# A change to a kernel

A Trainium2 kernel in Tile. Each change is traced through the code before it is run; then its result is given, and at the end why.

## The inputs

From the reference program:

~~~python
D_MODEL = 1024
BATCH = 1
SEQ = 256
DEPTH = 4
DEC_BATCH = 8
DEC_SEQ = 1
PAST_LEN = 2048
PAGE_SIZE = 128
N_MIXERS = 3
N_A = (DEPTH + 2) // 3
N_B = (DEPTH + 1) // 3
N_C = DEPTH // 3
CONV_A_W = 3
POOL_WINDOWS = (2, 4, 8, 16)
N_POOL_GROUPS = len(POOL_WINDOWS)
POOL_GROUP = D_MODEL // N_POOL_GROUPS
POOL_HIST = max(POOL_WINDOWS) - 1
CONV_C_W = 31
C_INNER = D_MODEL
MLP_HIDDEN = 4 * D_MODEL
EPS = 1e-6
kernel_name = "hybrid_conv_pool_conformer_decoder_step"
_first_inputs = setup_inputs
_narrow_inputs = setup_inputs
~~~

The reference program's inputs, by name, type and shape:

~~~text
x_prompt: float32 [1, 256, 1024]
x_sample: float32 [8, 1, 1024]
state_conv_a: float32 [2, 8, 2, 1024]
state_pool: float32 [1, 8, 15, 1024]
state_conv_c: float32 [1, 8, 30, 1024]
norm_mix_g: float32 [4, 1024]
norm_mlp_g: float32 [4, 1024]
norm_final_g: float32 [1024]
a_w_in: float32 [2, 1024, 3072]
a_conv_w: float32 [2, 3, 1024]
a_w_out: float32 [2, 1024, 1024]
b_w_group: float32 [1, 4, 256, 256]
b_scale: float32 [1, 1024]
c_w_pw1: float32 [1, 1024, 2048]
c_b_pw1: float32 [1, 2048]
c_conv_w: float32 [1, 31, 1024]
c_conv_b: float32 [1, 1024]
c_ln_g: float32 [1, 1024]
c_ln_b: float32 [1, 1024]
c_w_pw2: float32 [1, 1024, 1024]
c_b_pw2: float32 [1, 1024]
mlp_w1: float32 [4, 1024, 4096]
mlp_w2: float32 [4, 4096, 1024]
~~~

## The kernel

This version passes the check below. Parts that the changes do not touch are left out, as marked.

~~~python
from contextlib import ExitStack
import concourse.bass as bass
import concourse.tile as tile
from concourse import mybir
from concourse._compat import with_exitstack
from concourse.masks import make_identity
F32 = mybir.dt.float32
F32R = mybir.dt.float32r
AF = mybir.ActivationFunctionType
ALU = mybir.AluOpType
D = 1024
NB = D // 128
SEQ = 256
DB = 8
T = SEQ + DB
EPS = 1e-6
HID = 4096
RING = 5
STAGE = 3
EARLY = 10
@with_exitstack
def decoder_trunk(ctx: ExitStack, tc: tile.TileContext, i, o):
    nc = tc.nc
    P = 128
    const = ctx.enter_context(tc.tile_pool(name="const", bufs=1))
    wst = ctx.enter_context(tc.tile_pool(name="wst", bufs=STAGE))
    wsp = ctx.enter_context(tc.tile_pool(name="wsp", bufs=RING))
    act = ctx.enter_context(tc.tile_pool(name="act", bufs=1))
    tmp = ctx.enter_context(tc.tile_pool(name="tmp", bufs=2))
    io = ctx.enter_context(tc.tile_pool(name="io", bufs=2))
    pmm = ctx.enter_context(tc.tile_pool(name="pmm", bufs=6, space=bass.MemoryType.PSUM))
    pst = ctx.enter_context(tc.tile_pool(name="pst", bufs=1, space=bass.MemoryType.PSUM))
    ptp = ctx.enter_context(tc.tile_pool(name="ptp", bufs=1, space=bass.MemoryType.PSUM))
    ctx.enter_context(tc.manual_schedule())
    ident = const.tile([P, P], F32, name="ident")
    ones = const.tile([P, P], F32, name="ones")
    scratch = const.tile([P, 1], F32, name="scratch")
    def unit(w, r0, c0):
        return w[r0:r0 + 1024, c0:c0 + 256].rearrange("(k p) c -> p k c", p=P)
    units = []
    def mixer_units(layer):
        kind = layer % 3
        if kind == 0:
            w, wo = i["a_w_in"][layer // 3], i["a_w_out"][layer // 3]
            for j in range(4):
                for part in (1, 2, 0):
                    units.append(unit(w, 0, part * D + j * 256))
            for j in range(4):
                units.append(unit(wo, 0, j * 256))
        elif kind == 1:
            units.append(i["b_w_group"][0].rearrange("g (k p) e -> p (g k) e", p=P))
        else:
            for j in range(4):
                for part in (1, 0):
                    units.append(unit(i["c_w_pw1"][0], 0, part * D + j * 256))
            for j in range(4):
                units.append(unit(i["c_w_pw2"][0], 0, j * 256))
    def mlp_units(layer):
        for h in range(2):
            for j in range(8):
                units.append(unit(i["mlp_w1"][layer], 0, h * 2048 + j * 256))
            for j in range(4):
                for g in range(2):
                    units.append(unit(i["mlp_w2"][layer], h * 2048 + g * 1024, j * 256))
    for layer in range(4):
        mixer_units(layer)
# ... lines 67 to 74 left out
    def load_to(n):
        while nxt_load[0] < min(n, len(units)):
            u = nxt_load[0]
            t = wst.tile([P, 8, 256], F32, tag="wst", name="wst")
            if u == 0:
                nc.sync.dma_start(out=t[:, 0:4], in_=units[u][:, 0:4])
                load_xin(1)
                nc.sync.dma_start(out=t[:, 4:8], in_=units[u][:, 4:8])
            else:
                nc.sync.dma_start(out=t, in_=units[u])
            staged[u] = t
            nxt_load[0] += 1
    def split_to(n):
        while nxt_split[0] < min(n, len(units)):
            u = nxt_split[0]
            nxt_split[0] += 1
            background.extend((u, k) for k in range(0, 8, 2))
    def piece(u, k):
        if k == 0:
            load_to(u + STAGE)
            split[u] = (
                wsp.tile([P, 8, 256], F32R, tag="whi", name="whi"),
                wsp.tile([P, 8, 256], F32R, tag="wlo", name="wlo"),
# ... lines 98 to 103 left out
        if k == 6:
            staged.pop(u)
    def pump(n, more=True):
        n += min(n, max(0, len(background) - 4)) * more
        for _ in range(min(n, len(background))):
            piece(*background.pop(0))
    def next_unit(begun=False):
        u = taken[0]
        taken[0] += 1
        while background and background[0][0] <= u and not begun:
            piece(*background.pop(0))
        split.pop(u - 1, None)
        return split[u]
    def done_units():
        split_to(taken[0] + RING)
    tails = []
    def tick():
        while tails:
            tails.pop(0)()
    later = []
    lag = [0]
    def run_later(n):
        for _ in range(min(n, len(later))):
            later.pop(0)()
    def mm(ps, w, c, k, xh, xl, n, first, last):
        hi, lo = w
        s = slice(c * P, (c + 1) * P)
        nc.tensor.matmul(ps[:, :n], hi[:, k, s], xh[:, :n], start=first, stop=False)
        nc.tensor.matmul(ps[:, :n], hi[:, k, s], xl[:, :n], start=False, stop=False)
        nc.tensor.matmul(ps[:, :n], lo[:, k, s], xh[:, :n], start=False, stop=last)
    def psum():
        return pmm.tile([P, 512], F32, tag="mm", name="mm")
    nc.gpsimd.memset(ones, 1.0)
    make_identity(nc, ident)
    xin = wsp.tile([P, 2, D], F32, tag="whi", name="xin")
    early = wsp.tile([P, 2, D], F32, tag="wlo", name="early")
    xs, sta = early[:DB, 0], early[:32, 1]
    vrows = io.tile([P, 5, P], F32, tag="io", name="vrows")
    pv = const.tile([P, 424], F32, name="pv")
    def load_xin(h):
        s = slice(h * 512, (h + 1) * 512)
        nc.sync.dma_start(out=xin[:, :, s], in_=i["x_prompt"][0, :, s].rearrange("(b p) d -> p b d", p=P))
    def load_vec(slot, r0, v):
        nc.sync.dma_start(out=vrows[r0:r0 + v.shape[0], slot, :], in_=v)
    def rows(ap):
        return ap.rearrange("l (k p) -> (l k) p", p=P)
# ... lines 150 to 162 left out
    nc.sync.dma_start(out=sta, in_=i["state_conv_a"].rearrange("l b t d -> (l b t) d"))
    V0 = {"mix": 0, "acw": 32, "mlp": 80, "fin": 112, "bsc": 120, "bpw1": 128, "cb": 144, "lng": 152, "lnb": 160,
          "bpw2": 168, "ccw": 176}
    def col(name, k):
        c = V0[name] + k
        return pv[:, c:c + 1]
    def vectors(slots):
        ps, c0 = psum(), slots[0][2]
        for slot, n, c in slots:
            nc.tensor.transpose(ps[:, c - c0:c - c0 + n], vrows[0:n, slot, :], ident[:n, :n])
        nc.vector.tensor_copy(out=pv[:, c0:c + n], in_=ps[:, 0:c - c0 + n])
    xall = act.tile([P, NB, T], F32, name="xall")
    x = [xall[:, k, :] for k in range(NB)]
    xh = [act.tile([P, T + DB], F32R, name=f"xh{k}") for k in range(NB)]
    xl = [act.tile([P, T + DB], F32R, name=f"xl{k}") for k in range(NB)]
    acc = act.tile([P, T], F32, name="acc")
    r = act.tile([P, T], F32, name="r")
    r2 = act.tile([P, T], F32, name="r2")
    def split_x(src, g, h, l):
        if g is None:
            nc.scalar.copy(h, src)
            tails.append(
                lambda: nc.vector.tensor_tensor(out=l, in0=src, in1=h.bitcast(F32), op=ALU.subtract)
            )
        else:
            nc.scalar.activation(h, src, AF.Copy, scale=g)
            tails.append(
                lambda: nc.vector.scalar_tensor_tensor(
                    out=l, in0=src, scalar=g, in1=h.bitcast(F32), op0=ALU.mult, op1=ALU.subtract
                )
            )
    def add_square(k):
        if k == 0:
            nc.scalar.activation(acc, x[k], AF.Square)
        else:
            sq = tmp.tile([P, T], F32, tag="sq", name="sq")
            nc.scalar.activation(sq, x[k], AF.Square)
            nc.gpsimd.tensor_tensor(out=acc, in0=acc, in1=sq, op=ALU.add)
    def x_ready(k, g):
        split_x(x[k], g(k), xh[k][:, :T], xl[k][:, :T])
        add_square(k)
    def rsqrt(v, s, out):
        nc.scalar.activation(s, v, AF.Sqrt)
        nc.vector.reciprocal(out, s)
        nc.vector.tensor_tensor(out=s, in0=out, in1=out, op=ALU.mult)
        nc.vector.scalar_tensor_tensor(out=s, in0=s, scalar=-0.5, in1=v, op0=ALU.mult, op1=ALU.mult)
        nc.vector.scalar_tensor_tensor(out=out, in0=s, scalar=1.5, in1=out, op0=ALU.add, op1=ALU.mult)
    def mean(out, sums):
        nc.vector.tensor_scalar(out=out, in0=sums, scalar1=1.0 / D, scalar2=EPS, op0=ALU.mult, op1=ALU.add)
    def root_table():
        nc.scalar.activation(scratch, ones[:, 0:1], AF.Sqrt)
    def root_tiles(n):
        return (
            tmp.tile([P, n], F32, tag="rv", name="rv", bufs=1),
            tmp.tile([P, n], F32, tag="rs", name="rs", bufs=1),
        )
    def stat_chain():
        ss = pst.tile([P, T], F32, tag="st", name="st")
        nc.tensor.matmul(ss, ones, acc, start=True, stop=True)
        v, s = root_tiles(T)
        mean(v, ss)
        rsqrt(v, s, r)
    def opening_unit(uh, ul, parts=None):
        w = next_unit(parts is not None)
        pss = [psum(), psum()]
        for k in range(NB):
            if parts:
                parts(k)
            elif k == NB - 1:
                tick()
            for c in range(2):
                mm(pss[c], w, c, k, uh[k], ul[k], T, k == 0, k == NB - 1)
        done_units()
        return pss
    def behind(evac, c, ps, flush=False, splits=2):
        if len(later) > lag[0]:
            run_later(1)
        rest = evac(c, ps)
        if flush:
            rest()
            tick()
            pump(splits, False)
        else:
            pump(splits)
            tick()
            rest()
    def blocks(uh, ul, evac, flush=False):
        w = next_unit()
        for c in range(2):
            ps = psum()
            for k in range(NB):
                mm(ps, w, c, k, uh[k], ul[k], T, k == 0, k == NB - 1)
            if c == 1:
                done_units()
            behind(evac, c, ps, flush and c == 1)
    def ahead(uh, ul, between, within):
        w = next_unit()
        pss = [psum(), psum()]
        for c in range(2):
            for k in range(NB):
                if c == 1 and k == 2:
                    within()
                mm(pss[c], w, c, k, uh[k], ul[k], T, k == 0, k == NB - 1)
            if c == 0:
                between()
        done_units()
        return pss
    def opened(pss, evac):
        for c in range(2):
            behind(evac, c, pss[c])
    def wave(n, uh, ul, before, late=0, pss=None):
        ws = [next_unit() for _ in range(n)]
        pss = pss or [psum() for _ in range(2 * n)]
        for k in range(NB):
            before(k)
            for lows in (False, True):
                for j, ps in enumerate(pss):
                    (hi, lo), s = ws[j // 2], slice(j % 2 * P, (j % 2 + 1) * P)
                    if lows:
                        nc.tensor.matmul(ps[:, :T], hi[:, k, s], ul[k][:, :T], start=False, stop=k == NB - 1)
                    else:
                        nc.tensor.matmul(ps[:, :T], hi[:, k, s], uh[k][:, :T], start=k == 0, stop=False)
                        nc.tensor.matmul(ps[:, :T], lo[:, k, s], uh[k][:, :T], start=False, stop=False)
        for j in range(2 * n - late, 2 * n):
            pss.append(psum())
            for k in range(NB):
                mm(pss[j], ws[j // 2], j % 2, k, uh[k], ul[k], T, k == 0, k == NB - 1)
        done_units()
        return pss
    def load_x(k):
        ps = psum()
# ... lines 294 to 306 left out
    apre = [const.tile([P, NB, DB], F32, name=f"apre{l}") for l in range(2)]
    cpre = const.tile([P, NB, DB], F32, name="cpre")
    held = {}
    def prepare_a():
        st = sta
        ps = psum()
        for k in range(NB):
            nc.tensor.transpose(ps[:, k * 32:(k + 1) * 32], st[:, k * P:(k + 1) * P], ident[:32, :32])
        sa = tmp.tile([P, NB, 2, DB, 2], F32, tag="sa", name="sa", bufs=1)
        nc.vector.tensor_copy(out=sa.rearrange("p k l b t -> p (k l b t)"), in_=ps[:, :256])
        for l in range(2):
            part = tmp.tile([P, NB, DB], F32, tag="sp", name="sp", bufs=1)
# ... lines 319 to 323 left out
    def selector(name, n, skip, width):
        t = const.tile([n * width, n], F32, name=name)
        nc.gpsimd.memset(t, 1.0)
        nc.gpsimd.affine_select(
            out=t, in_=t, compare_op=ALU.is_ge, fill=0.0, base=-skip, pattern=[[-width, n]], channel_multiplier=1
        )
        nc.gpsimd.affine_select(
            out=t, in_=t, compare_op=ALU.is_ge, fill=0.0, base=width - 1, pattern=[[width, n]], channel_multiplier=-1
        )
        return t
    band = {}
    def pool_bands(g):
        if g == 0:
            band["steps"] = band_steps()
        band["steps"][g]()
    def band_steps():
        edge = const.tile([P, 15], F32, name="edge")
# ... lines 341 to 344 left out
        count = const.tile([P, 15], F32, name="count")
# ... lines 346 to 352 left out
        def build(g):
            win = 2 << g
            t = tmp.tile([P, T], F32, tag="sa", name="bnd", bufs=1)
# ... lines 356 to 376 left out
        def rounded(g):
            t = band[g]
            band[g] = act.tile([P, T], F32R, tag=f"gs{g}", name=f"band{g}")
            nc.scalar.copy(band[g], t)
        def step(g):
            def run():
                if g > 0:
                    rounded(g - 1)
                if g < 4:
                    build(g)
            return run
        return [step(g) for g in range(5)]
    def load_b():
        held["b"] = io.tile([120, D], F32, tag="io", name="stb")
        nc.sync.dma_start(out=held["b"], in_=i["state_pool"][0].rearrange("b t d -> (b t) d"))
        held["sel"] = [selector(f"selb{g}", DB, 16 - (2 << g), 15) for g in range(4)]
    def prepare_b():
        st, sel = held.pop("b"), held.pop("sel")
        ps = psum()
        for k in range(NB):
            nc.tensor.matmul(ps[:, k * DB:(k + 1) * DB], st[:, k * P:(k + 1) * P], sel[k // 2], start=True, stop=True)
        bpre = tmp.tile([P, NB, DB], F32, tag="sp", name="bpre", bufs=1)
        nc.vector.tensor_copy(out=bpre.rearrange("p k b -> p (k b)"), in_=ps[:, :64])
        for k in range(NB):
            split_x(bpre[:, k, :], None, xh[k][:, T:], xl[k][:, T:])
        tick()
    def load_c(h):
        if h == 0:
            held["w"] = io.tile([120, D], F32, tag="io", name="wrow")
            for b in range(4):
                nc.sync.dma_start(out=held["w"][30 * b:30 * b + 30, :], in_=i["c_conv_w"][0, 0:30, :])
            held["sel"] = selector("selc", 4, 0, 30)
        st = io.tile([120, D], F32, tag="io", name="stc")
        nc.sync.dma_start(out=st, in_=i["state_conv_c"][0, 4 * h:4 * h + 4].rearrange("b t d -> (b t) d"))
        held["c"] = st
    def prepare_c(h):
        st = held.pop("c")
        nc.gpsimd.tensor_tensor(out=st, in0=st, in1=held["w"], op=ALU.mult)
        def sums():
            ps = psum()
            for k in range(NB):
                nc.tensor.matmul(
                    ps[:, k * 4:(k + 1) * 4], st[:, k * P:(k + 1) * P], held["sel"], start=True, stop=True
                )
            nc.vector.tensor_copy(
                out=cpre[:, :, 4 * h:4 * h + 4], in_=ps[:, :32].rearrange("p (k b) -> p k b", k=NB)
            )
        later.append(sums)
    class RowsOut:
        def __init__(self, finish, scale=None):
            self.finish, self.scale = finish, scale
        def put(self, k, src):
            if k == 0:
                self.t = io.tile([P, D], F32, tag="io", name="rows")
            if k % 4 == 0:
                self.ps = ptp.tile([P, 512], F32, tag="tp", name="tp")
            c = (k % 4) * P
            nc.tensor.transpose(self.ps[:, c:c + P], src, ident)
            if k % 4 == 3:
                dst = self.t[:, (k - 3) * P:(k + 1) * P]
                if self.scale is None:
                    nc.scalar.copy(dst, self.ps)
                else:
                    nc.scalar.activation(dst, self.ps, AF.Copy, scale=self.scale)
            if k == NB - 1:
                self.finish(self.t)
    def add_x(k, ps, ready, bias=None):
        if bias is None:
            nc.vector.tensor_tensor(out=x[k], in0=ps[:, :T], in1=x[k], op=ALU.add)
        else:
            nc.vector.scalar_tensor_tensor(
                out=x[k], in0=ps[:, :T], scalar=bias, in1=x[k], op0=ALU.add, op1=ALU.add
            )
        return lambda: ready(k)
    def hidden(n):
        return (
            [act.tile([P, T], F32R, tag=f"uh{m}", name=f"uh{m}") for m in range(n)],
            [act.tile([P, T], F32R, tag=f"ul{m}", name=f"ul{m}") for m in range(n)],
        )
    def mixer_a(l, ready, parts=None, extra=None):
        uh, ul = hidden(NB)
        def finish(t):
            nc.gpsimd.dma_start(out=o["new_conv_a_prompt"][l, 0], in_=t[118:120, :])
            nc.gpsimd.dma_start(out=o["new_conv_a_sample"][l, :, 1, :], in_=t[120:128, :])
        out_rows = RowsOut(finish)
        cs, zs, chs = {}, {}, {}
        def evac_c(e, ps):
            t1 = tmp.tile([P, T], F32, tag="t1", name="t1")
            nc.vector.tensor_tensor(out=t1, in0=ps[:, :T], in1=r2, op=ALU.mult)
            cs[e] = t1
            return lambda: None
        def evac_h(e, ps):
            ch = tmp.tile([P, 2 + T], F32, tag="ch", name="ch", bufs=3)
            nc.gpsimd.memset(ch[:, 0:2], 0.0)
            nc.vector.tensor_tensor(out=ch[:, 2:2 + T], in0=ps[:, :T], in1=cs.pop(e), op=ALU.mult)
            z = tmp.tile([P, T], F32, tag="z", name="z")
            def more():
                for t in (1, 0):
                    nc.vector.scalar_tensor_tensor(
                        out=z[:, :SEQ], in0=ch[:, t:t + SEQ], scalar=col("acw", (l * 3 + t) * 8 + e),
                        in1=z[:, :SEQ], op0=ALU.mult, op1=ALU.add,
                    )
                nc.gpsimd.tensor_tensor(out=z[:, SEQ:], in0=z[:, SEQ:], in1=apre[l][:, e, :], op=ALU.add)
                nc.gpsimd.tensor_tensor(out=z, in0=z, in1=r, op=ALU.mult)
            def rest():
                nc.scalar.activation(z, ch[:, 2:2 + T], AF.Copy, scale=col("acw", (l * 3 + 2) * 8 + e))
                tails.append(more)
            zs[e] = z
            chs[e] = ch
            return rest
        def evac_b(e, ps):
            later.append(lambda ch=chs.pop(e): out_rows.put(e, ch[:, 2 + T - P:2 + T]))
            u = tmp.tile([P, T], F32, tag="u", name="u")
            nc.vector.tensor_tensor(out=u, in0=ps[:, :T], in1=zs.pop(e), op=ALU.mult)
            return lambda: split_x(u, None, uh[e], ul[e])
        def scales():
            stat_chain()
            nc.vector.tensor_tensor(out=r2, in0=r, in1=r, op=ALU.mult)
        for j in range(4):
            for part in (evac_c, evac_h, evac_b):
                ev = lambda c, ps: part(2 * j + c, ps)
                if j == 0 and part is evac_c:
                    pss = opening_unit(xh, xl, parts)
                    if not extra:
                        scales()
                        opened(pss, ev)
                elif j == 0 and part is evac_h and extra:
                    second = ahead(xh, xl, *extra)
                    scales()
                    pump(4, False)
                    for some, part_ in ((pss, evac_c), (second, evac_h)):
                        for c in range(2):
# ... lines 509 to 511 left out
                else:
                    blocks(xh, xl, ev, j == 3 and part is evac_b)
        pss = opening_unit(uh, ul)
        opened(pss, lambda c, ps: add_x(c, ps, ready))
        for j in range(1, 4):
            blocks(uh, ul, lambda c, ps: add_x(2 * j + c, ps, ready), j == 3)
    def mixer_b(g_mix, ready):
        wh, wl = next_unit()
        spans = [(0, 128), (112, 128), (224, 48)]
        y, yh, yl = {}, {}, {}
        def products(h):
            for b, (c0, n) in enumerate(spans):
                ps = y[h, b] = psum()
                for g in (2 * h, 2 * h + 1):
                    dst = ps[:n, (g % 2) * 256:(g % 2) * 256 + 256]
                    for k in (2 * g, 2 * g + 1):
                        a, al = xh[k][:, c0:c0 + n], xl[k][:, c0:c0 + n]
                        nc.tensor.matmul(dst, a, wh[:, k], start=k == 2 * g, stop=False)
                        nc.tensor.matmul(dst, a, wl[:, k], start=False, stop=False)
                        nc.tensor.matmul(dst, al, wh[:, k], start=False, stop=k == 2 * g + 1)
        ss = pst.tile([P, T], F32, tag="st", name="st")
        rb = const.tile([P, 4], F32, name="rb")
# ... lines 534 to 545 left out
        for k in range(NB):
            t = act.tile([P, P], F32, tag=f"u{'hl'[k % 2]}{12 + k // 2}", name=f"keep{k}")
            nc.gpsimd.tensor_tensor(out=t, in0=x[k][:, T - P:T], in1=g_mix(k).to_broadcast([P, P]), op=ALU.mult)
            keep.append(t)
        def rows_split(g):
            rest = []
            for b, (c0, n) in enumerate(spans):
                src = y[g // 2, b][:n, (g % 2) * 256:(g % 2) * 256 + 256]
                scale = rb[:n, (0, 1, 3)[b]:(0, 1, 3)[b] + 1]
                h = yh[g, b] = act.tile([P, 256], F32R, tag=f"uh{3 * g + b}", name=f"yh{3 * g + b}")[:n]
                l = yl[g, b] = act.tile([P, 256], F32R, tag=f"ul{3 * g + b}", name=f"yl{3 * g + b}")[:n]
# ... lines 557 to 567 left out
        maps = [(0, 128), (128, 112), (240, 24)]
        nxt = [psum() for _ in range(3)]
        def place(e, j):
            c0, n = maps[j]
            if e % 2 and j == 2:
                return nxt[2][:, T:T + 24] if e == 1 else pair[0][:, e * 24:e * 24 + 24]
            return pair[e // 2][:, e % 2 * T + c0:e % 2 * T + c0 + n]
        def pool(e, *js):
            g, c = divmod(e, 2)
            for j in js:
                c0, n = maps[j]
                rows_ = spans[j][1]
                for y_ in (yh, yl):
                    nc.tensor.matmul(
                        place(e, j), y_[g, j][:, c * P:(c + 1) * P], band[g][:rows_, c0:c0 + n],
                        start=y_ is yh, stop=y_ is yl,
                    )
        def pool_pair(g):
            pair[g] = (
                ptp.tile([P, 512], F32, tag="tp", name="tp") if g == 0
                else pst.tile([P, 512], F32, tag="st", name="st") if g == 1 else psum()
            )
            pool(2 * g, 0, 1, 2)
            pool(2 * g + 1, 0, 1)
        def cut(g):
            n = (2 << g) - 1
            for q in range(2):
                f = pair[g][:, q * T:q * T + n]
                nc.vector.tensor_tensor(out=f, in0=f, in1=band["count"][:, 0:n], op=ALU.mult)
        def put(e):
            ps = pair[e // 2]
            for c0, n, src in (
                ((0, T, ps[:, 0:T]),) if e % 2 == 0 else ((0, 240, ps[:, T:T + 240]), (240, 24, place(e, 2)))
            ):
                xe = x[e][:, c0:c0 + n]
                nc.vector.scalar_tensor_tensor(
                    out=xe, in0=src, scalar=col("bsc", e), in1=xe, op0=ALU.mult, op1=ALU.add
                )
            tick()
            ready(e)
        def put_pair(g):
            cut(g)
            put(2 * g)
            put(2 * g + 1)
# ... lines 612 to 620 left out
        def finish(t):
            nc.gpsimd.dma_start(out=o["new_pool_prompt"][0, 0], in_=t[105:120, :])
            nc.gpsimd.dma_start(out=o["new_pool_sample"][0, :, 14, :], in_=t[120:128, :])
# ... lines 624 to 629 left out
            if k in (2, 3):
                pool_pair(k)
                put_pair(k)
            if k == 4:
                tick()
            if k > 5:
                for e in range(4 * k - 24, 4 * k - 20):
                    out_rows.put(e, keep[e])
        return wave(2, xh, xl, before, 1, nxt)
    PE0 = 5
    wd = {}
    def prepare_taps():
        taps = pv[:, V0["ccw"]:V0["ccw"] + 248].rearrange("p (t e) -> p t e", e=8)[:, :, PE0:]
        n = NB - PE0
        wd["w"] = const.tile([P, 31, n, 2], F32, name="wd")
        h, l = (wd["w"][:, :, :, q:q + 1].rearrange("p t e o -> p t (e o)") for q in range(2))
        round_ = tmp.tile([P, 31, n], F32R, tag="sa", name="wdr", bufs=1)
        nc.scalar.copy(round_, taps)
        nc.scalar.copy(h, round_.bitcast(F32))
        nc.vector.tensor_tensor(out=l, in0=taps, in1=h, op=ALU.subtract)
    def add_bias():
        bias = pv[:, V0["cb"]:V0["cb"] + 8].rearrange("p (k o) -> p k o", o=1).to_broadcast([P, NB, DB])
        nc.gpsimd.tensor_tensor(out=cpre, in0=cpre, in1=bias, op=ALU.add)
    diags, made = {}, [0]
    taps = [(e, t) for e in range(PE0, NB) for t in range(31)]
    def diag_place(n):
        if n < EARLY:
            pool_, tag, bufs = (tmp, "ch", 3) if n < 3 else (act, f"dg{n}", 1)
            return pool_.tile([P, 2, P], F32R, tag=tag, name=f"diag{n}", bufs=bufs)
        return act.tile([P, 2, P], F32R, tag=diag_tag(n - EARLY), name=f"diag{n}")
    def diag_tag(n):
        if n < NB:
            return f"uh{NB + n}"
        n -= NB
        return f"u{'hl'[n % 2]}{n // 2 % 8}"
    def make_diag():
        n = made[0]
        if n == len(taps):
            return
        made[0] += 1
        e, t = taps[n]
        d = diag_place(n)
        w = wd["w"][:, t, e - PE0, :]
        if n >= 24 + EARLY and n % 5 in (1, 3):
            nc.gpsimd.tensor_tensor(
                out=d, in0=ident.rearrange("p (o c) -> p o c", o=1).to_broadcast([P, 2, P]),
                in1=w.rearrange("p (q o) -> p q o", o=1).to_broadcast([P, 2, P]), op=ALU.mult,
            )
        else:
            for q in range(2):
                nc.scalar.activation(d[:, q], ident, AF.Copy, scale=w[:, q:q + 1])
        diags[e, t] = d
    def early_diags(n):
        for _ in range(n):
            make_diag()
    def mixer_c(ready):
        lo_engine[0] = nc.gpsimd
        def finish(t):
            nc.gpsimd.dma_start(out=o["new_conv_c_prompt"][0, 0], in_=t[90:120, :])
            nc.gpsimd.dma_start(out=o["new_conv_c_sample"][0, :, 29, :], in_=t[120:128, :])
        out_rows = RowsOut(finish)
        run_later(len(later))
        lag[0] = 3
        dt = {}
        gb = [act.tile([P, 30 + T], F32, tag=f"ul{NB + e}", name=f"gb{e}") for e in range(NB)]
        zs = const.tile([P, NB, DB], F32, name="zs")
        zb, gh, gl, sg = {}, {}, {}, {}
        todo = {}
        last = [None]
        def z(e):
            return zb[e % 3][:, (e // 3) * SEQ:(e // 3 + 1) * SEQ] if e < PE0 else zb[e][:, :SEQ]
        def do_taps(n, even=False):
            for _ in range(n):
                free = [e for e in todo if todo[e]]
                if not free:
                    return
                others = [e for e in free if e != last[0]] or free
                e = max(others, key=lambda e: len(todo[e]) + (e == 3) * 3) if even and last[0] == 2 else min(others)
                last[0] = e
                t = todo[e].pop(0)
                nc.vector.scalar_tensor_tensor(
                    out=z(e), in0=gb[e][:, t:t + SEQ], scalar=col("ccw", t * 8 + e), in1=z(e),
                    op0=ALU.mult, op1=ALU.add,
                )
        def sample_sum(e):
            t1 = tmp.tile([P, DB], F32, tag="zs", name="zs1")
            nc.gpsimd.tensor_tensor(
                out=t1, in0=gb[e][:, 30 + SEQ:], in1=col("ccw", 30 * 8 + e).to_broadcast([P, DB]), op=ALU.mult
            )
            nc.gpsimd.tensor_tensor(out=zs[:, e, :], in0=t1, in1=cpre[:, e, :], op=ALU.add)
        def evac_g(e, ps):
            t1 = tmp.tile([P, T], F32, tag="t1", name="t1")
            nc.vector.tensor_tensor(out=t1, in0=ps[:, :T], in1=r, op=ALU.mult)
            sg[e] = tmp.tile([P, T], F32, tag="u", name="u")
            do_taps(5)
            return lambda: nc.scalar.activation(sg[e], t1, AF.Sigmoid, bias=col("bpw1", 8 + e))
        def evac_a(e, ps):
            t1 = tmp.tile([P, T], F32, tag="t1", name="t1")
            nc.vector.tensor_tensor(out=t1, in0=ps[:, :T], in1=r, op=ALU.mult)
            nc.gpsimd.memset(gb[e][:, 0:30], 0.0)
            nc.vector.scalar_tensor_tensor(
                out=gb[e][:, 30:], in0=t1, scalar=col("bpw1", e), in1=sg.pop(e), op0=ALU.add, op1=ALU.mult
            )
            later.append(lambda: out_rows.put(e, gb[e][:, 30 + T - P:]))
            def rest():
                if e < PE0:
                    if e < 3:
                        zb[e] = psum()
                    nc.scalar.activation(
                        z(e), gb[e][:, 30:30 + SEQ], AF.Identity, scale=col("ccw", 30 * 8 + e), bias=col("cb", e)
                    )
                    todo[e] = list(range(30))
                else:
                    gh[e] = act.tile([P, 30 + SEQ], F32R, tag=f"gs{2 * (e - PE0)}", name=f"gh{e}")
                    gl[e] = act.tile([P, 30 + SEQ], F32R, tag=f"gs{2 * (e - PE0) + 1}", name=f"gl{e}")
                    nc.scalar.copy(gh[e], gb[e][:, :30 + SEQ])
                    tails.append(
                        lambda: nc.vector.tensor_tensor(
                            out=gl[e], in0=gb[e][:, :30 + SEQ], in1=gh[e].bitcast(F32), op=ALU.subtract
                        )
                    )
                if e > 0:
                    for _ in range(4 if e < 4 else 3):
                        make_diag()
                sample_sum(e)
                do_taps(4)
            return rest
        for j in range(4):
            for part in (evac_g, evac_a):
                ev = lambda c, ps: part(2 * j + c, ps)
                if j == 0 and part is evac_g:
                    pss = opening_unit(xh, xl)
                    stat_chain()
                    opened(pss, ev)
                else:
                    blocks(xh, xl, ev)
        tick()
        def conv_step(e, t):
            if t == 0:
                zb[e] = psum()
            while (e, t) not in diags:
                make_diag()
            ps, d = zb[e], diags.pop((e, t))
            a, al = gh[e][:, t:t + SEQ], gl[e][:, t:t + SEQ]
            nc.tensor.matmul(ps[:, :SEQ], d[:, 0], a, start=t == 0, stop=False)
            nc.tensor.matmul(ps[:, :SEQ], d[:, 0], al, start=False, stop=False)
            nc.tensor.matmul(ps[:, :SEQ], d[:, 1], a, start=False, stop=t == 30)
            if made[0] - 16 <= (e - PE0) * 31 + t:
                make_diag()
        mu = tmp.tile([P, T], F32, tag="z", name="mu")
        some = 2
        def first_mean():
            for e in range(NB):
                dt[e] = act.tile([P, T], F32, tag=f"uh{NB + e}", name=f"d{e}")
            ss = pst.tile([P, T], F32, tag="st", name="st")
            for e in range(some):
                nc.scalar.copy(dt[e][:, :SEQ], z(e))
                nc.gpsimd.tensor_copy(out=dt[e][:, SEQ:], in_=zs[:, e, :])
            def means():
                ss = pst.tile([P, T], F32, tag="st", name="st")
                for e in range(some):
                    nc.tensor.matmul(ss, ones, dt[e], start=e == 0, stop=e == some - 1)
                return ss
            return means
        sums = {}
        def apart(e):
            if e in (3, 4, 7):
                bias = col("cb", e) if e >= PE0 else 0.0
                nc.vector.scalar_tensor_tensor(
                    out=dt[e][:, :SEQ], in0=z(e), scalar=bias, in1=mu[:, :SEQ], op0=ALU.add, op1=ALU.subtract
                )
            else:
                if e >= some:
                    bias = col("cb", e) if e >= PE0 else 0.0
                    nc.scalar.activation(dt[e][:, :SEQ], z(e), AF.Identity, bias=bias)
                nc.gpsimd.tensor_tensor(out=dt[e][:, :SEQ], in0=dt[e][:, :SEQ], in1=mu[:, :SEQ], op=ALU.subtract)
            nc.gpsimd.tensor_tensor(out=dt[e][:, SEQ:], in0=zs[:, e, :], in1=mu[:, SEQ:], op=ALU.subtract)
            sq = gb[e][:, :T]
            nc.scalar.activation(sq, dt[e], AF.Square)
            summing.append((e, sq))
        def add_sums():
            if not sums:
                sums["d"] = ptp.tile([P, 512], F32, tag="tp", name="tp")
                sums["q"] = pst.tile([P, T], F32, tag="st", name="st")
            e, sq = summing.pop(0)
            first, final = counted[0] == 0, counted[0] == NB - 1
            counted[0] += 1
            nc.tensor.matmul(sums["d"][:, :T], ones, dt[e], start=first, stop=final)
            nc.tensor.matmul(sums["q"], ones, sq, start=first, stop=final)
        summing, counted = [], [0]
        total, done = sum(len(v) for v in todo.values()), 0
        for n, (e, t) in enumerate(taps):
            conv_step(e, t)
            if n % 8 == 7:
                pump(1)
            if n >= 24 and n % 4 == 0:
                run_later(1)
            want = (total - 3) * (n + 1) // len(taps)
            do_taps(want - done, not (todo[0] or todo[1]))
            done = want
            if n == 84:
                root_table()
            if n == 52:
                means = first_mean()
            if n == 60:
                ss = means()
            if n == 66:
                nc.vector.tensor_scalar_mul(mu, ss, 1.0 / (P * some))
            for at, e in ((68, 0), (71, 1), (74, 5), (78, 6), (84, 2)):
                if n == at:
                    apart(e)
                if n == at + 8:
                    add_sums()
        run_later(NB)
        apart(3)
        do_taps(1)
        apart(7)
        do_taps(3)
        apart(4)
        for e in range(3):
            add_sums()
        pump(len(background))
        lo_engine[0] = nc.vector
        keep_clock(32)
        lag[0] = 0
        v, s = root_tiles(T)
        rz = tmp.tile([P, T], F32, tag="z", name="rz")
        m2 = tmp.tile([P, T], F32, tag="sq", name="m2")
        nc.vector.tensor_scalar_mul(mu, sums["d"][:, :T], 1.0 / D)
        nc.scalar.activation(m2, sums["d"][:, :T], AF.Square, scale=1.0 / D)
        mean(v, sums["q"])
        nc.vector.tensor_tensor(out=v, in0=v, in1=m2, op=ALU.subtract)
        rsqrt(v, s, rz)
        for e in range(NB):
            nc.gpsimd.tensor_tensor(out=dt[e], in0=dt[e], in1=mu, op=ALU.subtract)
        uh, ul = hidden(NB)
        st = {}
        def normed(e):
            nc.vector.tensor_tensor(out=dt[e], in0=dt[e], in1=rz, op=ALU.mult)
            s = tmp.tile([P, T], F32, tag="ch", name="sgm", bufs=3)
            nc.scalar.activation(s, dt[e], AF.Sigmoid, scale=col("lng", e), bias=col("lnb", e))
            y = gb[e][:, :T]
            if e == 0:
                nc.vector.tensor_scalar(
                    out=y, in0=dt[e], scalar1=col("lng", e), scalar2=col("lnb", e), op0=ALU.mult, op1=ALU.add
                )
            else:
                nc.scalar.activation(y, dt[e], AF.Identity, scale=col("lng", e), bias=col("lnb", e))
            st[e] = s
        def gated(e):
            s = st.pop(e)
            nc.vector.tensor_tensor(out=dt[e], in0=gb[e][:, :T], in1=s, op=ALU.mult)
            split_x(dt[e], None, uh[e], ul[e])
        def before(k):
            if k == 0:
                normed(0)
                gated(0)
                normed(1)
            if k + 2 < NB:
                normed(k + 2)
            tick()
            if k + 1 < NB:
                gated(k + 1)
        pss = wave(3, uh, ul, before)
        for e, ps in enumerate(pss):
            behind(lambda c, ps: add_x(c, ps, ready, col("bpw2", c)), e, ps, False, 0)
        blocks(uh, ul, lambda c, ps: add_x(6 + c, ps, ready, col("bpw2", 6 + c)), True)
    def mlp(ready, tasks={}, opening=None):
        for h in range(2):
            uh, ul = hidden(2 * NB)
            def evac(m, ps):
                t1 = tmp.tile([P, T], F32, tag="t1", name="t1")
                nc.vector.scalar_tensor_tensor(
                    out=t1, in0=ps[:, :T], scalar=0.0, in1=r, op0=ALU.max, op1=ALU.mult
                )
                def rest():
                    u = tmp.tile([P, T], F32, tag="u", name="u")
                    nc.scalar.activation(u, t1, AF.Square)
                    split_x(u, None, uh[m], ul[m])
                return rest
            j = 0
            while j < 8:
                for task in tasks.get((h, j), ()):
                    task()
                if h == 0 and j == 0:
                    pss = opening or opening_unit(xh, xl)
                    stat_chain()
                    for m, ps in enumerate(pss):
                        behind(evac, m, ps)
                    j += len(pss) // 2
                else:
                    blocks(xh, xl, lambda c, ps: evac(2 * j + c, ps))
                    j += 1
            def summed(e, ps):
                if h == 1:
                    return add_x(e, ps, ready)
                nc.vector.tensor_tensor(out=x[e], in0=ps[:, :T], in1=x[e], op=ALU.add)
                return lambda: None
            for j in range(4):
                ps2 = [psum(), psum()]
                for g in range(2):
                    w = next_unit()
                    for c in range(2):
                        for k in range(NB):
                            kk = g * NB + k
                            mm(ps2[c], w, c, k, uh[kk], ul[kk], T, kk == 0, kk == 15)
                        if c == 1:
                            done_units()
                        if g == 0:
                            behind(lambda c, ps: lambda: None, c, None)
                        else:
                            behind(summed, 2 * j + c, ps2[c], h == 1 and j == 3 and c == 1)
    def gains(name, layer):
        return lambda k: x_ready(k, lambda e: col(name, layer * 8 + e))
    def keep_clock(n, warm=None):
        warm = psum() if warm is None else warm
        for _ in range(n):
            nc.tensor.matmul(warm[:, 0:128], ones, ones, start=True, stop=True)
    root_table()
    keep_clock(7)
    vectors([(0, 32, 0)])
    split_to(RING)
    def next_piece():
        piece(*background.pop(0))
    for k in range(3):
        load_x(k)
# ... lines 956 to 976 left out
    def pass_states():
        nc.gpsimd.dma_start(out=o["new_conv_a_sample"][:, :, 0, :], in_=i["state_conv_a"][:, :, 1, :])
        nc.gpsimd.dma_start(out=o["new_pool_sample"][0, :, 0:14, :], in_=i["state_pool"][0, :, 1:15, :])
        nc.gpsimd.dma_start(out=o["new_conv_c_sample"][0, :, 0:29, :], in_=i["state_conv_c"][0, :, 1:30, :])
    def after_first():
        for k in (6, 7):
            next_piece()
            add_square(k)
    def in_second():
        vectors([(1, 96, 32), (2, 48, 128), (3, 128, 176), (4, 120, 304)])
        prepare_a()
        next_piece()
        next_piece()
    mixer_a(0, gains("mlp", 0), first_parts, (after_first, in_second))
    tasks = {(0, 1): [pass_states], (0, 2): [load_b], (1, 6): [prepare_b]}
    for g, at in enumerate(((0, 2), (0, 4), (0, 6), (1, 0), (1, 2))):
        tasks.setdefault(at, []).append(lambda g=g: pool_bands(g))
    mlp(gains("mix", 1), tasks)
    opening = mixer_b(lambda k: col("mix", 8 + k), gains("mlp", 1))
    mlp(
        gains("mix", 2),
        {(1, 0): [lambda: load_c(0)], (1, 3): [lambda: prepare_c(0)], (1, 5): [lambda: load_c(1), prepare_taps],
         (1, 6): [lambda: early_diags(5)],
         (1, 7): [lambda: early_diags(5), lambda: prepare_c(1), lambda: later.append(add_bias)]},
        opening,
    )
    mixer_c(gains("mlp", 2))
    mlp(gains("mix", 3))
    mixer_a(1, gains("mlp", 3))
    starts = [0, 128, T - P]
    back, ys = {}, []
    def to_rows(k):
        h, c = divmod(k, 4)
        if k == 0:
            ys.extend(io.tile([P, D], F32, tag="io", name=f"ys{b}") for b in range(2))
            ys.append(wst.tile([P, 2, D], F32, tag="wst", name="ys2")[:, 0])
        for b, c0 in enumerate(starts):
            if c == 0:
                back[h, b] = psum()
            nc.tensor.transpose(back[h, b][:, c * P:(c + 1) * P], x[k][:, c0:c0 + P], ident)
            if k == 3:
                nc.scalar.copy(ys[b][:, 0:512], back[h, b])
    last_square = tmp.tile([P, T], F32, tag="sq", name="sq")
    def last_ready(k):
        if k < NB - 1:
            add_square(k)
        else:
            nc.scalar.activation(last_square, x[k], AF.Square)
        nc.scalar.activation(x[k], x[k], AF.Copy, scale=col("fin", k))
        later.append(lambda: to_rows(k))
    mlp(last_ready)
    ss = pst.tile([P, T], F32, tag="st", name="st")
    for n, sq in enumerate((acc, last_square)):
        for b, c0 in enumerate(starts):
            c = n * 3 + b
            nc.tensor.matmul(ss[:, c:c + 1], sq[:, c0:c0 + P], ones[:, 0:1], start=True, stop=True)
    run_later(NB)
    rt = tmp.tile([P, 3], F32, tag="rt", name="rt", bufs=1)
# ... lines 1035 to 1050 left out
_INS = ['x_prompt', 'x_sample', 'state_conv_a', 'state_pool', 'state_conv_c', 'norm_mix_g', 'norm_mlp_g',
        'norm_final_g', 'a_w_in', 'a_conv_w', 'a_w_out', 'b_w_group', 'b_scale', 'c_w_pw1', 'c_b_pw1', 'c_conv_w',
        'c_conv_b', 'c_ln_g', 'c_ln_b', 'c_w_pw2', 'c_b_pw2', 'mlp_w1', 'mlp_w2']
_OUTS = [('y_prompt', (1, 256, 1024)), ('y_sample', (8, 1, 1024)), ('new_conv_a_prompt', (2, 1, 2, 1024)),
# ... lines 1055 to 1057 left out
def kernel(**inputs):
# ... lines 1059 to 1062 left out
    from concourse.bass_utils import run_bass_kernel_spmd as _run
    nc = _bacc.Bacc("TRN2", target_bir_lowering=False, num_devices=1)
    arrays, ins, outs = {}, {}, {}
    for name in _INS:
        a = _np.ascontiguousarray(inputs[name])
        arrays[f"in_{name}_dram"] = a
        ins[name] = nc.dram_tensor(f"in_{name}_dram", a.shape, _mybir.dt.from_np(a.dtype), kind="ExternalInput").ap()
    for name, shape in _OUTS:
        outs[name] = nc.dram_tensor(f"out_{name}_dram", shape, _mybir.dt.float32, kind="ExternalOutput").ap()
# ... lines 1072 to 1076 left out
~~~

## The check

Each version is built for the chip and then run in the instruction-level simulator with its race detector on. The run must end, and the outputs must be finite and agree with the reference within bounds. A version can fail by a data race, a semaphore race, a deadlock, NaN or inf, wrong values, a read of memory that it has not written, or a refusal by the build. The simulator fills memory that was never written with NaN and refuses most reads of bytes that still belong to an earlier tile. Tile gives a tile its slot at its first write; tiles of one tag take their slots in the order in which the code first writes them, while other ready work may be reordered; a deadlock over slots is found when the kernel is built.

## Change 1, to the kernel above

~~~diff
--- before.py
+++ after.py
@@ -17,7 +17,7 @@
 HID = 4096
 RING = 5
 STAGE = 3
-EARLY = 10
+EARLY = 8
 @with_exitstack
 def decoder_trunk(ctx: ExitStack, tc: tile.TileContext, i, o):
     nc = tc.nc
@@ -177,7 +177,6 @@
     xl = [act.tile([P, T + DB], F32R, name=f"xl{k}") for k in range(NB)]
     acc = act.tile([P, T], F32, name="acc")
     r = act.tile([P, T], F32, name="r")
-    r2 = act.tile([P, T], F32, name="r2")
     def split_x(src, g, h, l):
         if g is None:
             nc.scalar.copy(h, src)
@@ -455,6 +454,7 @@
         )
     def mixer_a(l, ready, parts=None, extra=None):
         uh, ul = hidden(NB)
+        r2 = act.tile([P, T], F32, tag="dg3", name="r2")
         def finish(t):
             nc.gpsimd.dma_start(out=o["new_conv_a_prompt"][l, 0], in_=t[118:120, :])
             nc.gpsimd.dma_start(out=o["new_conv_a_sample"][l, :, 1, :], in_=t[120:128, :])
@@ -636,22 +636,22 @@
                 for e in range(4 * k - 24, 4 * k - 20):
                     out_rows.put(e, keep[e])
         return wave(2, xh, xl, before, 1, nxt)
-    PE0 = 5
+    PE0, SHARE = 5, 10
+    taps = [(PE0 - 1, t) for t in range(SHARE)] + [(e, t) for e in range(PE0, NB) for t in range(31)]
     wd = {}
     def prepare_taps():
-        taps = pv[:, V0["ccw"]:V0["ccw"] + 248].rearrange("p (t e) -> p t e", e=8)[:, :, PE0:]
-        n = NB - PE0
+        cols = pv[:, V0["ccw"]:V0["ccw"] + 248].rearrange("p (t e) -> p t e", e=8)[:, :, PE0 - 1:]
+        n = NB - PE0 + 1
         wd["w"] = const.tile([P, 31, n, 2], F32, name="wd")
         h, l = (wd["w"][:, :, :, q:q + 1].rearrange("p t e o -> p t (e o)") for q in range(2))
         round_ = tmp.tile([P, 31, n], F32R, tag="sa", name="wdr", bufs=1)
-        nc.scalar.copy(round_, taps)
+        nc.scalar.copy(round_, cols)
         nc.scalar.copy(h, round_.bitcast(F32))
-        nc.vector.tensor_tensor(out=l, in0=taps, in1=h, op=ALU.subtract)
+        nc.vector.tensor_tensor(out=l, in0=cols, in1=h, op=ALU.subtract)
     def add_bias():
         bias = pv[:, V0["cb"]:V0["cb"] + 8].rearrange("p (k o) -> p k o", o=1).to_broadcast([P, NB, DB])
         nc.gpsimd.tensor_tensor(out=cpre, in0=cpre, in1=bias, op=ALU.add)
     diags, made = {}, [0]
-    taps = [(e, t) for e in range(PE0, NB) for t in range(31)]
     def diag_place(n):
         if n < EARLY:
             pool_, tag, bufs = (tmp, "ch", 3) if n < 3 else (act, f"dg{n}", 1)
@@ -669,7 +669,7 @@
         made[0] += 1
         e, t = taps[n]
         d = diag_place(n)
-        w = wd["w"][:, t, e - PE0, :]
+        w = wd["w"][:, t, e - PE0 + 1, :]
         if n >= 24 + EARLY and n % 5 in (1, 3):
             nc.gpsimd.tensor_tensor(
                 out=d, in0=ident.rearrange("p (o c) -> p o c", o=1).to_broadcast([P, 2, P]),
@@ -695,12 +695,14 @@
         zs = const.tile([P, NB, DB], F32, name="zs")
         zb, gh, gl, sg = {}, {}, {}, {}
         todo = {}
-        last = [None]
+        last, shared = [None], []
         def z(e):
-            return zb[e % 3][:, (e // 3) * SEQ:(e // 3 + 1) * SEQ] if e < PE0 else zb[e][:, :SEQ]
+            if e < PE0 - 1:
+                return zb[e % 3][:, (e // 3) * SEQ:(e // 3 + 1) * SEQ]
+            return zb[e][:, :SEQ] if e >= PE0 else zb[PE0][:, SEQ:]
         def do_taps(n, even=False):
             for _ in range(n):
-                free = [e for e in todo if todo[e]]
+                free = [e for e in todo if todo[e] and (e < PE0 - 1 or shared)]
                 if not free:
                     return
                 others = [e for e in free if e != last[0]] or free
@@ -732,7 +734,7 @@
             )
             later.append(lambda: out_rows.put(e, gb[e][:, 30 + T - P:]))
             def rest():
-                if e < PE0:
+                if e < PE0 - 1:
                     if e < 3:
                         zb[e] = psum()
                     nc.scalar.activation(
@@ -740,8 +742,8 @@
                     )
                     todo[e] = list(range(30))
                 else:
-                    gh[e] = act.tile([P, 30 + SEQ], F32R, tag=f"gs{2 * (e - PE0)}", name=f"gh{e}")
-                    gl[e] = act.tile([P, 30 + SEQ], F32R, tag=f"gs{2 * (e - PE0) + 1}", name=f"gl{e}")
+                    gh[e] = act.tile([P, 30 + SEQ], F32R, tag=f"gs{2 * (NB - 1 - e)}", name=f"gh{e}")
+                    gl[e] = act.tile([P, 30 + SEQ], F32R, tag=f"gs{2 * (NB - 1 - e) + 1}", name=f"gl{e}")
                     nc.scalar.copy(gh[e], gb[e][:, :30 + SEQ])
                     tails.append(
                         lambda: nc.vector.tensor_tensor(
@@ -765,16 +767,17 @@
                     blocks(xh, xl, ev)
         tick()
         def conv_step(e, t):
-            if t == 0:
-                zb[e] = psum()
+            if t == 0 and e != PE0:
+                zb[max(e, PE0)] = psum()
             while (e, t) not in diags:
                 make_diag()
-            ps, d = zb[e], diags.pop((e, t))
+            out, d = z(e), diags.pop((e, t))
+            stop = t == (SHARE - 1 if e < PE0 else 30)
             a, al = gh[e][:, t:t + SEQ], gl[e][:, t:t + SEQ]
-            nc.tensor.matmul(ps[:, :SEQ], d[:, 0], a, start=t == 0, stop=False)
-            nc.tensor.matmul(ps[:, :SEQ], d[:, 0], al, start=False, stop=False)
-            nc.tensor.matmul(ps[:, :SEQ], d[:, 1], a, start=False, stop=t == 30)
-            if made[0] - 16 <= (e - PE0) * 31 + t:
+            nc.tensor.matmul(out, d[:, 0], a, start=t == 0, stop=False)
+            nc.tensor.matmul(out, d[:, 0], al, start=False, stop=False)
+            nc.tensor.matmul(out, d[:, 1], a, start=False, stop=stop)
+            if made[0] - 16 <= taps.index((e, t)):
                 make_diag()
         mu = tmp.tile([P, T], F32, tag="z", name="mu")
         some = 2
@@ -794,7 +797,7 @@
         sums = {}
         def apart(e):
             if e in (3, 4, 7):
-                bias = col("cb", e) if e >= PE0 else 0.0
+                bias = col("cb", e) if e >= PE0 - 1 else 0.0
                 nc.vector.scalar_tensor_tensor(
                     out=dt[e][:, :SEQ], in0=z(e), scalar=bias, in1=mu[:, :SEQ], op0=ALU.add, op1=ALU.subtract
                 )
@@ -817,14 +820,18 @@
             nc.tensor.matmul(sums["d"][:, :T], ones, dt[e], start=first, stop=final)
             nc.tensor.matmul(sums["q"], ones, sq, start=first, stop=final)
         summing, counted = [], [0]
+        todo[PE0 - 1] = list(range(SHARE, 31))
         total, done = sum(len(v) for v in todo.values()), 0
         for n, (e, t) in enumerate(taps):
             conv_step(e, t)
+            if (e, t) == (PE0, 30):
+                shared.append(True)
+            n -= SHARE
             if n % 8 == 7:
                 pump(1)
             if n >= 24 and n % 4 == 0:
                 run_later(1)
-            want = (total - 3) * (n + 1) // len(taps)
+            want = (total - 3) * (n + 1 + SHARE) // len(taps)
             do_taps(want - done, not (todo[0] or todo[1]))
             done = want
             if n == 84:
~~~

### Trace

1. Hunks in the diff's order.
 - `EARLY` goes from 10 to 8: how many diagonals get places of their own.
 - The `act` tile `r2` is dropped, and becomes a per-call tile of tag `dg3` in `mixer_a`.
 - `PE0, SHARE = 5, 10`; `taps` gets ten entries `(4, t)` in front (103 in all). `wd` widens to 4 columns, and `wdr` in tag `sa` widens with it.
 - `make_diag` indexes `wd` with `e - PE0 + 1`.
 - `z(4)` moves to `zb[5][:, 256:512]`; `do_taps` skips e=4 until `shared`.
 - `rest` treats e=4 as a TensorE channel; `gh`/`gl` take tags `gs{2*(7-e)}` and the next.
 - `conv_step` changes its bank and stop; `apart` changes its bias.
 - The loop sets `todo[4]`, sets `shared` and shifts `n` by 10.

2. Does `EARLY = 8` agree with everything that counts on it? The tasks that build early diagonals are untouched: `(1, 6): [lambda: early_diags(5)]` and `(1, 7): [lambda: early_diags(5), ...]`. They call `make_diag` ten times, for n = 0..9. In `diag_place`:
 - n = 0, 1, 2 use `tmp` tag `ch` (3 slots).
 - n = 3..7 use `dg3`..`dg7`.
 - n = 8 fails `n < EARLY`, so its tag is `diag_tag(0)`, which is `uh8`.
 - n = 9 gets `diag_tag(1)`, which is `uh9`.
 With the old value 10 the same ten calls ended at `dg9`, and `uh8` was first asked for inside `mixer_c`.

3. Who owns `uh8` at that moment? The tasks run inside the layer-1 `mlp`, h=1, before j=7. `hidden(2 * NB)` made tags `uh0`..`uh15` there. Hidden block m is written in `rest` through `split_x(u, None, uh[m], ul[m])`; blocks 8 and 9 come from j=4, so they are already written. Their readers are the `mlp_w2` matmuls, `mm(ps2[c], w, c, k, uh[kk], ul[kk], ...)` with kk=8 and 9 at g=1. Those are emitted after j=7 has finished. Pool `act` has `bufs=1`, so each tag has one slot.

4. Followed in order: at (1,7) the n=8 diagonal is written by ScalarE, since `n >= 24 + EARLY` is false. The line is `nc.scalar.activation(d[:, q], ident, AF.Copy, ...)`. This first write needs the `uh8` slot, which is released only after the TensorE matmuls on kk=8. Behind it on ScalarE come the `Square` and the copies to `uh14` and `uh15` for j=7. The kernel enters `tc.manual_schedule()`, whose name says that the written order is kept, and the Trainium skill's PSUM page gives ScalarE's queue as strict FIFO.

5. Does TensorE reach the kk=8 matmuls without ScalarE? Nearly. With j=0, g=0 it reads kk=0..7, and with g=1 it starts at kk=8, c=0. The release needs every reader of `uh8`, though: j=0..3, c=0..1. The c=0 run of j=0 already continues through kk=14 and 15, which need `uh14` and `uh15` from ScalarE. ScalarE stands behind the n=8 diagonal. The cycle is: diagonal 8 waits for the last readers of `uh8`; those follow the kk=14 matmuls; kk=14 waits for ScalarE's copy of block 14; that copy is queued behind diagonal 8. It does not depend on timing. Only a scheduler that moved the ScalarE copy past the diagonal could avoid it.

6. `r2` in `dg3`. `scales()` writes it, and `evac_c` reads it after that in both branches (partly left out). In `mixer_a(0)` its last read precedes diagonal 3 by a whole layer; in `mixer_a(1)` diagonal 3 has been consumed by tap n=3. This closes.

7. Space in bytes per partition: `gs6` and `gs7` add 2 x 1144; `dg8` and `dg9` drop 2 x 1024; `r2` drops 1056; `dg3` grows by 32; `wd` goes from 744 to 992. The net is -536. `wdr` is 496 bytes, inside tag `sa`.

8. Bank of `zb[5]`. Taps (4,0..9) accumulate in the right half, starting with `start` at t=0. Then (5,0) with `start=True` clears the written-bits of the whole bank, but not data, as the PSUM page states. The right half's group stopped at t=9 and gets no further matmul, so its sum stays. `do_taps` adds to it on VectorE only after (5,30), the last matmul in that bank. Same-bank accesses by two engines are ordered by dependency tracking. VectorE has one PSUM tensor input plus SBUF `gb`, fp32 out: legal.

9. Tap arithmetic for e=4: TensorE covers 0..9 and `todo[4] = range(10, 31)` covers the rest, 30 included; `gb[4][:, 30:286]` lies inside 294 columns. The bias moves from the dropped activation into `apart` through `e >= PE0 - 1`. The `wd` column for e=4 is 0 and its slice begins at `PE0 - 1`: matching.

10. Does e=3 finish before `apart(3)`? The evacuations do 62 of 120 taps, leaving 58, plus 21 gives total 79. The loop issues 76. At step 41 (e=5 done), 30 are issued, leaving about 28 for channels 2 and 3. Channel 2 then takes every other pick; 3 and 4 share the others and then alternate, so 3 runs out first and about three taps of e=4 remain. `do_taps(1)` and `do_taps(3)` finish them before `apart(4)`. Channel 2 ends well before shifted n=84.

11. `gs` tags: e=4 takes 6/7, e=5 takes 4/5, e=6 takes 2/3, e=7 takes 0/1. The bands in `gs0`..`gs3` were last read in `mixer_b`. This closes.

12. Weighing: the tap split, bank sharing, bias and space hold. The fault is the count of early diagonals: ten are built with eight private places, and two take `uh8`/`uh9` while the MLP still has to read them. The forecast is a slot deadlock found at the build; the remaining doubt is whether the builder reorders ScalarE work under manual scheduling.

Verdict before the run: it deadlocks (chance of passing: 7 in 100).

### Result

The version deadlocked.

~~~text
DeadlockException: Deadlock detected!
Tile wst_6135 (needed by I-6136, InstDMACopy from kernel.py::84) is waiting for a slot of tag 'wst' (without tag= or offset=, a tile's tag is its name) of pool 'wst' (bufs=3); all of that tag's slots are held by wst_5864, wst_5945, wst_6034.
Tile diag8_6055 (needed by I-6056, InstActivation from kernel.py::680) is waiting for a slot of tag 'uh8' of pool 'act' (bufs=1); all of that tag's slots are held by uh8_5461.
If the tiles on a line above must be live at the same time, raise bufs= for their tag or give some of them another tag.
  line 1079, in kernel: with _tile.TileContext(nc) as tc:
~~~

## Trying a fix

Step 5 found it: `diag8_6055` waits for tag `uh8`, held by `uh8_5461`; the `wst_6135` line is the load side of the same stall. `EARLY` fell to 8 while ten diagonals stay requested. Requesting eight fits the freed places; restoring `dg8` and `dg9` would undo the change.

~~~diff
--- before.py
+++ after.py
@@ -1005,5 +1005,5 @@
         {(1, 0): [lambda: load_c(0)], (1, 3): [lambda: prepare_c(0)], (1, 5): [lambda: load_c(1), prepare_taps],
          (1, 6): [lambda: early_diags(5)],
-         (1, 7): [lambda: early_diags(5), lambda: prepare_c(1), lambda: later.append(add_bias)]},
+         (1, 7): [lambda: early_diags(EARLY - 5), lambda: prepare_c(1), lambda: later.append(add_bias)]},
         opening,
     )
~~~

The MLP now makes diagonals 0 to 7 only, in `ch` and `dg3` to `dg7`. `mixer_c` makes 24 more before its taps, 32 in all: 8 private, 8 in `uh8` to `uh15`, 16 in the ring. Diagonal 32 is made after tap 16 frees its slot. No space is added. The remaining risk is a fault in the shared bank or in left-out lines, which the deadlock hid; the printed counts favour a pass. Chance of passing: 85 in 100.

The patched version passed the check.

The run confirms that eight early diagonals close the stall over `uh8`, and it shows no fault in the shared bank; it was not made on a chip. The patch cures the fault for the check. It gives up building two diagonals during the MLP. "would undo the change" is too strong: `EARLY = 10` reverts one line, untried here, and adds 2048 bytes. That the `wst` line belongs to the same stall rests partly on left-out lines.

## Why change 1 failed

The message states the wait: a first write waits until a slot of its tag is free, and the one slot of `uh8` was held. From the code follows the rest: under `manual_schedule`, such a write must not stand on its engine ahead of work which the last readers of the held tile need. Before the change, `EARLY = 10` protected the same two calls of five, because n = 8 and 9 went to `dg8` and `dg9`.

On a chip. The build stops while the instructions are being ordered, so no program exists and nothing reaches a chip.

The trace in hindsight. The forecast was right. Step 2 decided it by counting n = 0 to 9 against `n < EARLY`; steps 3 to 5 found the holder, its readers and the cycle. The message confirms the waiting tile, its tag and the holder; the readers and the cycle follow from the code. Step 7's sum recounts to -536 bytes, and step 10's to 62 evacuation taps, 79 left and 76 issued, with three of channel 4 remaining. The patched version passed with the tap split, the bank sharing and the bias of steps 8 to 10 unchanged. Step 4 took the kept order from the name `manual_schedule`, a guess; the deadlock settles that open doubt of step 12 for these writes. Step 6 rested partly on left-out lines of `mixer_a`. The trace did not foresee the `wst` line of the message.

To carry over. When a constant that sets how many tiles get places of their own is lowered, or more such tiles are requested, count the calls that fill those places, and check who holds the overflow tag at that moment and whether its last readers depend on work queued behind the new write.
